# A change to a kernel

A Trainium2 kernel in raw Bass. Each change is traced through the code before it is run; then its result is given, and at the end why.

## The inputs

From the reference program:

~~~python
D_MODEL = 1024
BATCH = 1
SEQ = 512
DEPTH = 1
CHUNK = 64
MAX_STREAM_CHUNKS = 64
POOL_WINDOWS = (2, 4, 8, 16)
POOL_GROUPS = len(POOL_WINDOWS)
D_POOL = D_MODEL // 2
POOL_GW = D_POOL // POOL_GROUPS
D_CONV = D_MODEL // 2
CONV_WIDTH = 31
N_HEADS = 8
QK_NOPE = 64
QK_ROPE = 32
V_HEAD = 64
Q_LORA = 384
KV_LORA = 256
ROPE_THETA = 10000.0
Q_BLOCK = 128
N_BRANCH = 3
OFF_CONV = D_POOL
OFF_Q = OFF_CONV + 2 * D_CONV
OFF_KV = OFF_Q + Q_LORA
OFF_KR = OFF_KV + KV_LORA
OFF_GATE = OFF_KR + QK_ROPE
D_IN = OFF_GATE + N_BRANCH * D_MODEL
IN_SPLITS = (OFF_CONV, OFF_Q, OFF_KV, OFF_KR, OFF_GATE)
N_EXPERTS = 16
N_GROUPS = 4
EXPERTS_PER_GROUP = N_EXPERTS // N_GROUPS
TOPK_GROUPS = 1
TOP_K = 2
D_EXPERT = 512
MOE_BLOCK = 128
D_PLE = 256
DEEPNORM_ALPHA = (2 * DEPTH) ** 0.25
DEEPNORM_BETA = (8 * DEPTH) ** -0.25
LN_EPS = 1e-5
RMS_EPS = 1e-6
DEPTH_2 = 2
N_EVEN = (DEPTH_2 + 1) // 2
N_ODD = DEPTH_2 // 2
ALPHA = (2 * DEPTH_2) ** 0.25
BETA = (8 * DEPTH_2) ** -0.25
def setup_inputs(seed=0):
    out = dict(first_inputs(seed))
    for name, value in second_inputs(seed + 1).items():
        if name != "x":
            out[name + "_2"] = value
    return out
def setup_inputs(seed=0):
    import zlib
    import numpy as np
    out = dict(_drawn_inputs(seed))
    spreads = {}
    factors = {'conv_ln_b': 3.173,
     'q_norm_g': 5.097,
     'kv_norm_g': 4.255,
     'ssm_conv_b_2': 8.0,
     'ssm_d_2': 3.714,
     'ssm_norm_g_2': 8.0,
     'ffn_conv_b_2': 8.0}
    for name, (base, spread) in spreads.items():
        noise = np.random.default_rng([zlib.crc32(name.encode()), seed]).standard_normal(out[name].shape)
        drawn = base * np.exp(spread * noise) if base else spread * noise
        out[name] = jnp.asarray(drawn.astype(out[name].dtype))
    for name, factor in factors.items():
        out[name] = (out[name] * factor).astype(out[name].dtype)
    return out
~~~

## The kernel

This version passes the check below. Parts that the changes do not touch are left out, as marked.

~~~python
from contextlib import ExitStack
import numpy as np
import concourse.bass as bass
from concourse import mybir
F32 = mybir.dt.float32
I32 = mybir.dt.int32
ALU = mybir.AluOpType
ACT = mybir.ActivationFunctionType
AX = mybir.AxisListType
P = 128
S = 512
D = 1024
C8 = D // P
NT = S // P
NS = 4
SLAB = 8
# ... lines 17 to 20 left out
EXPERTS, FE, TOPK = 16, 512, 2
NEEDED = EXPERTS + (TOPK * S - EXPERTS) // P
NB = (NEEDED + 1) // 2 * 2 + 2
MORE_ROUNDS = (NB - 4) // 2
LEAST = (TOPK * S // P + 1) // 2 * 2
ALPHA1 = 2.0 ** 0.25
ALPHA2 = 4.0 ** 0.25
SSM_H, SSM_P, SSM_N = 16, 64, 128
FOX_H = 16
FF = 2816
FT = FF // P
NEG = -1e30
# ... lines 33 to 43 stand in the diff
def starts(rows, k):
    out, at = {}, 0
    for row in rows:
        out[row[0]] = at
        at += row[k]
    return out, at
SLAB0, NSLABS = starts(STAGES, 1)
T0, _ = starts(STAGES, 2)
A0, _ = starts(AUX, 1)
# ... lines 53 to 58 left out
       ("lnf1_g", 8), ("lnf1_b", 8), ("dt_bias", 1), ("a_log", 1), ("b_f", 1), ("router_bias", 16),
       ("router", 128), ("w_dt", 128), ("w_f", 128), ("pool_w", 512)]
PAR0, NPAR = starts(PAR, 1)
CST = [("ident", 128), ("ones", 128), ("mean_p", 128), ("mean_d", 128), ("mask_fox", 128), ("mask_mla", 128), ("mask_ssd", 128), ("invcnt", 64),
       ("before", 128), ("iota", NB), ("tokens", 4),
       ("invfreq", 1), ("sign", 1), ("ln_eps", 1), ("rms_eps", 1), ("zero", 1), ("one", 1), ("halfpi", 1)]
# ... lines 65 to 70 stand in the diff
           DTV=29712, DTE=30224, ACS=30736, TK=31248)
FFN = dict(G=0, PAD=11264, T=13320, SUMS=24576, E=28672)
FOX = dict(QH=0, KH=8192, V=16384, O=20480, PTS=24576, QB=25856, VB=26880, F=27392)
ARENA = 32800
class Count:
    def __init__(self, sem):
        self.sem, self.n, self.i, self.per = sem, 0, None, 0
    def inc(self, ins):
        ins.then_inc(self.sem, 1)
        self.n += 1
    def now(self, back=0):
        return self.n - back if self.i is None else self.i * self.per + (self.n - self.first * self.per - back)
    def enter(self, i, per, first=0):
        self.i, self.per, self.base, self.first = i, per, self.n, first
# ... lines 85 to 87 left out
def lin(i, per, base):
    return base if i is None else i * per + base
def one(ap):
    return ap.rearrange("p o n -> p (o n)")
def build(nc, w_stream, x, p, positions, par, cst, sel16, x_tok, slot_tok, y_slots, out):
    with ExitStack() as ctx:
        def sb(name, cols, dt=F32):
            return ctx.enter_context(nc.sbuf_tensor(name, [P, cols], dt))
        def sem(name):
            return ctx.enter_context(nc.semaphore(name))
        ring = sb("ring", NS * SLAB * P)
        Xt, Rt, SQt = sb("X", C8 * S), sb("R", C8 * S), sb("SQ", C8 * S)
        X, R, SQ = (t[:, :].rearrange("p (c s) -> p c s", s=S) for t in (Xt, Rt, SQt))
        part = sb("part", NPAR)
        cstt = sb("cstt", NCST)
        STD, RSTD = sb("STD", S), sb("RSTD", S)
        stat = sb("stat", 64)
        arena = sb("arena", ARENA)
# ... lines 106 to 111 stand in the diff
        squares_added = sem("squares_added")
        constants_loaded, x_loaded = sem("constants_loaded"), [sem(f"x_loaded{h}") for h in range(2)]
        loaded, p_loaded, sel_loaded = sem("loaded"), sem("p_loaded"), sem("sel_loaded")
        dve_step, act_step = sem("dve_step"), sem("act_step")
        ln_centred, ln_rstd, ln_scaled = sem("ln_centred"), sem("ln_rstd"), sem("ln_scaled")
        ln_squared, ln_done = sem("ln_squared"), sem("ln_done")
        r_centred, r_squared, r_sums, r_mean2, r_var, r_std, r_scaled, x_done = (
            sem(n) for n in ("r_centred", "r_squared", "r_sums", "r_mean2", "r_var", "r_std", "r_scaled", "x_done"))
        conv_in, pads_zero, pool_mixed, rope_q, k_rope, k_rope_in = (
            sem("conv_in"), sem("pads_zero"), sem("pool_mixed"), sem("rope_q"), sem("k_rope"), sem("k_rope_in"))
        att_q, att_v, att_masked, att_max, att_nm, att_rs, att_prob = (
            sem(n) for n in ("att_q", "att_v", "att_masked", "att_max", "att_nm", "att_rs", "att_prob"))
        merged, resid = sem("merged"), sem("resid")
        routed, xtok_sent, slots_known, experts_known, ints, table_zero, table_set, table_read = (
            sem(n) for n in ("routed", "xtok_sent", "slots_known", "experts_known", "ints", "table_zero", "table_set",
                             "table_read"))
        tok_sum, y_filled = sem("tok_sum"), sem("y_filled")
        xg_loaded, yo_sent = [sem(f"xg_loaded{n}") for n in range(2)], [sem(f"yo_sent{n}") for n in range(2)]
        yg_loaded = [sem(f"yg_loaded{n}") for n in range(2 * NT)]
        sc_in, sc_y, xbc_conv, xbc_done, dt_e, dt_ln, a_neg, dt_ready = (
            sem(n) for n in ("sc_in", "sc_y", "xbc_conv", "xbc_done", "dt_e", "dt_ln", "a_neg", "dt_ready"))
        ssd_dx, ssd_prev, ssd_l, ssd_e, ssd_m, ssd_d, ssd_u, dte = (
            sem(n) for n in ("ssd_dx", "ssd_prev", "ssd_l", "ssd_e", "ssd_m", "ssd_d", "ssd_u", "dte"))
        ffn_conv, ffn_g, ffn_silu = sem("ffn_conv"), sem("ffn_g"), sem("ffn_silu")
        st_prod, st_copy, st_sum, st_out, st_weights, st_inputs = (
            sem(n) for n in ("st_prod", "st_copy", "st_sum", "st_out", "st_weights", "st_inputs"))
        f_e, f_ln, f_cum, f_rows, f_ones = (sem(n) for n in ("f_e", "f_ln", "f_cum", "f_rows", "f_ones"))
        out_done = sem("out_done")
# ... lines 140 to 147 left out
        def ar(at, n, w=S, rows=slice(0, P)):
            return arena[rows, at:at + n * w].rearrange("p (c s) -> p c s", s=w)
        ident, ones, mean_p, mean_d = cm("ident"), cm("ones"), cm("mean_p"), cm("mean_d")
        _m, _o, _s, _x, _f = MIX, MOE, SSM, FOX, FFN
# ... lines 152 to 155 left out
        CQ, CKV, KT = ar(_m["CQ"], 3), ar(_m["CKV"], 2), ar(_m["KT"], 2)
# ... lines 157 to 159 left out
        XG, XST, YO = ar(_o["XG"], 2, D), ar(_o["XST"], 2 * C8, P), ar(_o["YO"], 2, D)
        SGB, ACTB, ACTT = (arena[:, _o[n]:_o[n] + S] for n in ("SGB", "ACTB", "ACTT"))
        PG, XTK, YG, MT = ar(_o["PG"], 8), ar(_o["XTK"], 4, D), ar(_o["YG"], 2 * NT, D), ar(_o["MT"], 4, D)
        PLE = ar(_o["PLE"], 2)
        SEL, AFF, CMP, RANK, KEEP, GSC, WTOK = (
            arena[:, _o["SEL"] + a:_o["SEL"] + b] for a, b in
            ((0, 128), (128, 256), (256, 512), (512, 576), (576, 640), (640, 656), (656, 720)))
        DEST, DTMP, CNT, BEND, BSTART, BCMP, BEXP = (
            arena[:, _o["SEL"] + a:_o["SEL"] + b] for a, b in
            ((720, 784), (784, 848), (848, 912), (912, 928), (928, 944), (944, 944 + 16 * NB),
             (944 + 16 * NB, 944 + 17 * NB)))
        RTMP = arena[:, _o["SEL"] + 944 + 17 * NB:_o["SEL"] + 944 + 17 * NB + MORE_ROUNDS]
        RCNT = arena[:, _o["SEL"] + 960 + 17 * NB:_o["SEL"] + 961 + 17 * NB]
        MISC = _o["SEL"] + 961 + 17 * NB
        DMM, DWT, KIN = arena[:, MISC:MISC + 8], arena[:, MISC + 8:MISC + 16], arena[:, MISC + 16:MISC + 80]
        DI, TOKI, BEI, ROUNDS, IDX, ZI = (
# ... lines 176 to 197 stand in the diff
        DTB = ar(_s["DT"], 6)
        DT, DTE, ACS, TK = (arena[:, _s[n]:_s[n] + S] for n in ("DTV", "DTE", "ACS", "TK"))
        IN1, IN2, XA = R[:, 0:2], R[:, 2:4], R[:, 4:8]
        CHP, XP = ar(_s["T"], 2, 514), ar(_s["T"] + 1028, 4, 515)
        FIRST = ar(_s["DT"], 4)
        EB, LB, MB, CSB = R[:, 0:2], R[:, 2:4], R[:, 4:6], R[:, 6:8]
        G, FP, TF = ar(_f["G"], FT), ar(_f["PAD"], 4, 514), ar(_f["T"], 4)
        H = S // 2
        SUMS = {stage: arena[:, at:at + 4096].rearrange("p (b q n) -> p b q n", b=2, q=4)
                for stage, at in (("s_in", _s["SUMS"]), ("up0", _f["SUMS"]), ("up1", _f["SUMS"]))}
        PROD = {stage: arena[:, at:at + H] for stage, at in (("s_in", _s["CB"]), ("up0", _f["E"]), ("up1", _f["E"]))}
        TS = SQt[:, :].rearrange("p (q k s) -> p q k s", q=4, k=4)
        XE = Xt[:, :].rearrange("p (k o s) -> p k o s", o=2, s=S)
        PLAIN = {"s_in": 0, "up0": 2, "up1": 2}
# ... lines 212 to 220 left out
        def st_at(kind, stage, p, n, i=None):
            per, each = dict(prod=(7, 2), copy=(3, 0), sum=(2, 0), out=(3, 2), weights=(1, 0))[kind]
            plain = PLAIN[stage]
            base = ST[stage][kind] + each * plain + per * (p - plain) + n
# ... lines 225 to 227 left out
        def pair_block(slab, q, k):
            at = ((slab + q // 2) % NS) * SLAB * P + (4 * (q % 2) + k) * P
# ... lines 230 to 244 left out
        NORMS = {}
        total = dict(centred=0, n=0, scaled=0, squared=0)
        def norm(name, c, src, dst, g, b, eps, fn=ACT.Identity, sq=SQ):
            last = {"ln2": A0["mout"]}.get(name, 0) + C8 - 1
            index = sum(m["summed"] for m in NORMS.values()) + 1
# ... lines 250 to 266 left out
        HALF = (slice(0, H), slice(H, S))
# ... lines 268 to 278 left out
        def norm_done(name, k=None):
            return NORMS[name]["scaled"] + (NORMS[name]["c"] if k is None else k + 1)
        def conv_gate_tile(m):
            return T0["branch"] + 32 + (m if m < 2 else 2 * m)
        def conv_proj_tile(m):
            return T0["branch"] + 32 + (2 + m if m < 2 else 2 * m + 1)
        block = ctx.enter_context(nc.Block())
        def m_ready(eng, t, i=None, per=0):
            eng.wait_ge(m_full, lin(i, per, t + 1))
        def a_ready(eng, t, i=None, per=0):
            eng.wait_ge(a_full, lin(i, per, t + 1))
        def m_read(eng, t, i=None, per=0):
# ... lines 291 to 296 stand in the diff
            return bank[4 + t % 4]
        @block.sync
        def _(sp):
            sp.dma_start(cstt[:, :], cst).then_inc(constants_loaded, 16)
            for h in range(2):
                sp.dma_start(X[:, 4 * h:4 * h + 4], x[h * S:(h + 1) * S].rearrange("(c p) s -> p c s", p=P))\
                    .then_inc(x_loaded[h], 16)
            sp.dma_start(part[:, :], par).then_inc(loaded, 16)
            sp.dma_start(KR.bitcast(I32), positions).then_inc(loaded, 16)
            def load(slab, row, i=None, per=0):
                if slab >= NS:
                    sp.wait_ge(slab_used, lin(i, per, slab - NS + 1))
                src = w_stream[row] if isinstance(row, int) else w_stream[bass.ds(row, 1)].rearrange("o p n -> p (o n)")
                sp.dma_start(ring[:, (slab % NS) * SLAB * P:(slab % NS + 1) * SLAB * P], src)\
                    .then_inc(slab_full[slab % NS], 16)
            def run(first, last, back):
                rounds = (last - first) // NS
                with sp.Fori(0, rounds) as i:
                    for slab in range(first, first + NS):
                        load(slab, i * NS + (slab - back), i, NS)
                for slab in range(first + rounds * NS, last):
                    load(slab, slab - back)
# ... lines 319 to 346 stand in the diff
                    sp.dma_start(out[k * P:(k + 1) * P, HALF[h]], X[:, k, HALF[h]]).then_inc(out_done, 16)
            sp.wait_ge(out_done, 2 * 16 * C8)
        @block.tensor
        def _(pe):
            st = dict(n=0, b=0, pending=False)
            def weights(width=1, i=None, per=0):
                if st["b"] == 0:
                    slab = st["n"]
                    pe.wait_ge(slab_full[slab % NS], lin(i, 16 * per // NS, 16 * (slab // NS + 1)))
                    st["pending"] = slab > 0
                at = ((st["n"] % NS) * SLAB + st["b"]) * P
                st["b"] += width
                if st["b"] == SLAB:
                    st["b"], st["n"] = 0, st["n"] + 1
                return ring[:, at:at + width * P]
            def signal(ins, final=None):
                if final is not None:
                    ins.then_inc(final, 1)
                elif st["pending"]:
                    ins.then_inc(slab_used, 1)
                    st["pending"] = False
            def tile(t, rhs, i=None, per_t=0, per_s=0, norm=None, ready=None, width=S, within=None):
                if t >= 4:
                    m_read(pe, t - 4, i, per_t)
                for k, r in enumerate(rhs):
# ... lines 372 to 376 left out
                    mm = pe.matmul(mbank(t)[:, 0:width], w, r, start=(k == 0), stop=(k == len(rhs) - 1))
# ... lines 378 to 380 left out
            def loop(rounds, tiles, slabs, body):
                n0 = st["n"]
# ... lines 383 to 386 left out
            def stats(name, waits=(), between=None):
# ... lines 388 to 391 left out
                if n["ln"]:
# ... lines 393 to 395 left out
                    for k, v in enumerate(src):
# ... lines 397 to 400 left out
                        mm = pe.matmul(abank(t)[:, :], ones, v, start=(k == 0), stop=(k == len(src) - 1))
# ... lines 402 to 408 left out
                for k in range(c):
# ... lines 410 to 413 left out
                    mm = pe.matmul(abank(t)[:, :], ones, n["sq"][:, k], start=(k == 0), stop=(k == c - 1))
# ... lines 415 to 445 left out
            def four_by_halves(t0, name, first, second):
                n0 = st["n"]
                for h in range(2):
                    for j in range(4):
                        t, slab = t0 + j, n0 + j
# ... lines 451 to 453 left out
                        for k in range(C8):
                            if j == 0:
                                pe.wait_ge(*done(name, h, k))
                            at = ((slab % NS) * SLAB + k) * P
                            mm = pe.matmul(mbank(t)[:, HALF[h]], ring[:, at:at + P], X[:, k, HALF[h]],
# ... lines 459 to 468 left out
            def attention(name):
# ... lines 470 to 481 left out
                def values(h, i=None):
# ... lines 483 to 485 left out
                    for n, blocks in enumerate((((0, 0), (1, 0), (2, 0), (3, 0)), ((1, 1), (2, 1), (3, 1)),
                                                ((2, 2), (3, 2), (3, 3)))):
                        a_read(pe, t + n - 4, i, per)
                        for m, (q, k) in enumerate(blocks):
                            tr = pe.transpose(abank(t + n)[:, m * P:(m + 1) * P],
# ... lines 491 to 494 left out
                    for k, at in enumerate((0, 512, 896, 1152)):
                        if k < 3:
                            a_read(pe, t + k, i, per)
                        mm = pe.matmul(abank(t + 3)[0:64, k * P:S], a["VB"][:, 4 * (h % 2) + k, :],
# ... lines 499 to 525 left out
            for k in range(2):
                w = weights(4)
                for t in range(NT):
                    mm = pe.matmul(mbank(T0["uv"] + t)[:, :], CKV[:, k, t * P:(t + 1) * P], w,
# ... lines 530 to 541 left out
            def branch(i):
# ... lines 543 to 559 left out
            def route(q):
# ... lines 561 to 563 left out
                for k in range(C8):
                    if q in (0, 2):
                        pe.wait_ge(*done("ln1", q // 2, k))
                    mm = pe.matmul(abank(t)[:, 16 * q:16 * q + 16], X[:, k, q * P:(q + 1) * P],
# ... lines 568 to 570 left out
            def x_by_token():
                for q in range(NT):
                    for half in range(2):
                        t = A0["xtok1"] + 2 * q + half
                        a_read(pe, t - 4)
                        for j in range(4):
                            tr = pe.transpose(abank(t)[:, j * P:(j + 1) * P], X[:, 4 * half + j, q * P:(q + 1) * P],
                                              ident)
                        tr.then_inc(a_full, 1)
# ... lines 580 to 588 left out
            for m in range(4, C8):
                tile(T0["pg"] + m, Xr)
                if m == 5:
                    t = A0["count"]
                    pe.wait_ge(routed, 1)
                    a_read(pe, t - 4)
                    for q in range(NT):
                        for r in range(q + 1):
                            pe.matmul(abank(t)[:, 16 * q:16 * q + 16], cm("before") if r == q else ones,
                                      KIN[:, 16 * r:16 * r + 16], start=(r == 0), stop=(r == q))
                    for r in range(NT):
# ... lines 600 to 642 stand in the diff
            up(0, 1)
# ... lines 644 to 660 stand in the diff
            for k in range(C8):
                t = A0["mout"] + k
                a_read(pe, t - 4)
                for q in range(NT):
                    pe.wait_ge(tok_sum, q + 1)
                    tr = pe.transpose(abank(t)[:, q * P:(q + 1) * P], MT[:, q, k * P:(k + 1) * P], ident)
                tr.then_inc(a_full, 1)
            stats("ln2", [(resid, 1)])
            t = A0["dt"]
            a_read(pe, t - 4)
            for k in range(C8):
                pe.wait_ge(ln_done, norm_done("ln2", k))
                mm = pe.matmul(abank(t)[0:16, :], pmat("w_dt", k, 16), X[:, k], start=(k == 0), stop=(k == C8 - 1))
            mm.then_inc(a_full, 1)
            def seven_products(stage, norm):
                n0, plain, t0 = st["n"], PLAIN[stage], ST[stage]["inputs"]
# ... lines 677 to 683 left out
                def eight_products():
                    for h in range(2):
                        for n in range(4):
                            slab = n0 + 2 * (n // 2)
# ... lines 688 to 692 left out
                            for k in range(C8):
# ... lines 694 to 696 left out
                                mm = pe.matmul(st_bank(stage, n)[:, HALF[h]], pair_block(slab, q, k // 2),
# ... lines 698 to 704 left out
                def pair(p, i, first=False):
                    slab = n0 + 2 * p
                    def total(q, k):
                        return SUMS[stage][:, p % 2, q, k * P:(k + 1) * P]
                    def product(out, w, v, start, used=0, normed=False, between=None):
                        for k in range(4):
# ... lines 711 to 714 left out
                            mm = pe.matmul(out, w(k), v(k), start=start and k == 0, stop=k == 3,
# ... lines 716 to 755 left out
            def sout_first(n):
# ... lines 757 to 761 left out
                for k in range(C8):
                    mm = pe.matmul(mbank(t)[:, :], weights(1), YY[:, k], start=(k == 0), stop=(n < 4 and k == C8 - 1))
                    signal(mm, m_full if n < 4 and k == C8 - 1 else None)
            def sout_more(m, g):
                t = T0["sout"] + 4 + m
                for k in range(4):
                    w = weights(1)
                    pe.wait_ge(ln_done, norm_done(f"grms{g}", k))
                    mm = pe.matmul(mbank(t)[:, :], w, YY[:, 8 + 4 * g + k], start=False, stop=(g == 1 and k == 3))
# ... lines 771 to 774 left out
            for n, src in enumerate((ACS, DT, DTE)):
                for c in range(NT):
                    tr = pe.transpose(abank(t)[:, 64 * n + 16 * c:64 * n + 16 * c + 16],
# ... lines 778 to 781 left out
            for g in range(2):
                t = A0["btok"] + g
                a_read(pe, t - 4)
                for c in range(NT):
                    tr = pe.transpose(abank(t)[:, c * P:(c + 1) * P], XBC[:, 8 + g, c * P:(c + 1) * P], ident)
                tr.then_inc(a_full, 1)
            for c in range(NT):
                for g in range(2):
                    t = A0["xtok"] + 2 * c + g
                    a_read(pe, t - 4)
                    for j in range(4):
                        tr = pe.transpose(abank(t)[:, j * P:(j + 1) * P], XBC[:, 4 * g + j, c * P:(c + 1) * P], ident)
                    tr.then_inc(a_full, 1)
            for g in range(2):
                t = A0["cb"] + g
                a_read(pe, t - 4)
                for c in range(NT):
                    cs = slice(c * P, (c + 1) * P)
                    mm = pe.matmul(abank(t)[:, cs], XBC[:, 8 + g, cs], XBC[:, 10 + g, cs], start=True, stop=True)
# ... lines 801 to 821 left out
            for j in range(C8):
# ... lines 823 to 833 left out
                for c in range(NT):
                    cs = slice(c * P, (c + 1) * P)
                    for h in (2 * j, 2 * j + 1):
                        r = slice(64 * (h % 2), 64 * (h % 2) + 64)
                        mm = pe.matmul(abank(t)[r, cs], XDT[:, c, h * 64:h * 64 + 64], MB[:, h % 2, cs],
                                       start=True, stop=(c == 0))
                    for h in (2 * j, 2 * j + 1):
                        r = slice(64 * (h % 2), 64 * (h % 2) + 64)
                        f = slice((h % 8) * 64, (h % 8) * 64 + 64)
                        if c:
                            mm = pe.matmul(abank(t)[r, cs], SQ[:, 2 * (c - 1) + h // 8, f], CSB[:, h % 2, cs],
# ... lines 845 to 889 left out
        def _(act):
# ... lines 891 to 1034 left out
            with act.Fori(0, 2) as i:
                for m in range(C8):
# ... lines 1037 to 1039 left out
                    act.activation(MSG[:, m % 2], mbank(t)[:, :], ACT.Sigmoid,
                                   bias=part[:, bass.ds(i * 8 + (PAR0["b_gate"] + m), 1)]).then_inc(m_out[t % 4], 1)
            def conv_gate(m):
                t = conv_gate_tile(m)
                m_read(act, conv_proj_tile(m - 2) if m >= 2 else T0["branch"] + 29 + 2 * m)
                m_ready(act, t)
                act.activation(MSG[:, m % 2], mbank(t)[:, :], ACT.Sigmoid, bias=pc("b_gate", 16 + m))\
                    .then_inc(m_out[t % 4], 1)
# ... lines 1048 to 1053 left out
            act.activation(AFF[:, 0:64], abank(t)[:, 0:64], ACT.Sigmoid).then_inc(a_out[t % 4], 1)
            for q in range(NT):
                for half in range(2):
                    t = A0["xtok1"] + 2 * q + half
                    a_ready(act, t)
                    act.activation(XTK[:, q, half * S:(half + 1) * S], abank(t)[:, :], ACT.Copy)\
                        .then_inc(a_out[t % 4], 1)
            for n in range(4, 8):
                a_read(act, A0["xtok1"] + n)
            act.dma_start(x_tok.rearrange("(q p) d -> p q d", p=P), XTK).then_inc(xtok_sent, 16)
            for m in range(C8):
                t = T0["pg"] + m
                m_ready(act, t)
# ... lines 1067 to 1089 stand in the diff
            silu(1)
            finish(0)
            silu(2)
            finish(1)
            silu(3)
            finish(2)
            rounds = rounds_to_run(act)
            with act.Fori(0, rounds) as i:
                silu(4, i)
# ... lines 1099 to 1108 stand in the diff
                a_ready(act, t)
                act.activation(b[0:16, 0], abank(t)[0:16, :], ACT.Identity, bias=pc(bias, 0, slice(0, 16)))\
                    .then_inc(a_out[t % 4], 1)
            def log1p_exp(b, n):
                act.wait_ge(dt_ln, 2 * n + 1)
# ... lines 1114 to 1117 left out
            def to_ends():
                act.wait_ge(dte, 1)
                for c in range(NT):
                    last = ACS[0:16, (c + 1) * P - 1:(c + 1) * P]
# ... lines 1122 to 1124 left out
            def copies(stage, p, i=None):
                a, e, b, c = (st_bank(stage, n)[:, 0:H] for n in range(4))
                act.wait_ge(st_prod, st_at("prod", stage, p, 1, i))
                act.activation(b, a, ACT.Copy).then_inc(st_copy, 1)
                act.wait_ge(st_prod, st_at("prod", stage, p, 2, i))
                act.activation(PROD[stage], e, ACT.Copy).then_inc(st_copy, 1)
                act.wait_ge(st_prod, st_at("prod", stage, p, 3, i))
                act.activation(c, b, ACT.Copy).then_inc(st_copy, 1)
# ... lines 1133 to 1266 left out
        def _(dve):
# ... lines 1268 to 1270 left out
            def norm_dve(name):
                n = NORMS[name]
                t = A0[name]
                if n["ln"]:
                    a_ready(dve, t)
                    for k in range(n["c"]):
                        ins = dve.scalar_tensor_tensor(out=n["src"][:, k], in0=abank(t)[:, :],
# ... lines 1278 to 1337 left out
            def add_up(k):
                if k:
                    sync()
                    ins = dve.tensor_tensor(SQ[:, 0], R[:, 0] if k == 1 else SQ[:, 0], R[:, k], ALU.add)
# ... lines 1342 to 1372 left out
            def residual_norm(name):
# ... lines 1374 to 1378 left out
                def shift(m):
                    if name == "lnm0" and m >= 4:
                        ins = dve.tensor_tensor(base(m), base(m), abank(t0)[:, :], ALU.subtract)
                    else:
                        ins = dve.scalar_tensor_tensor(out=base(m), in0=base(m), scalar=alpha, in1=abank(t0)[:, :],
# ... lines 1384 to 1400 left out
                def add_square(m, h):
# ... lines 1402 to 1404 left out
                    ins = dve.tensor_tensor(SUMSQ[:, cs], SUMSQ[:, cs], square_of(m)[:, cs], ALU.add)
# ... lines 1406 to 1416 left out
                def centre(h):
                    t, cs = t0 + 1 + 2 * h, HALF[h]
                    for k in range(C8):
                        ins = dve.tensor_tensor(R[:, k, cs], R[:, k, cs], abank(t)[:, 0:H], ALU.subtract)
# ... lines 1421 to 1659 left out
            for q in range(NT):
                c = slice(16 * q, 16 * q + 16)
                ins = dve.scalar_tensor_tensor(out=DEST[:, c], in0=BSTART, scalar=float(P), in1=abank(t)[:, c],
# ... lines 1663 to 1665 left out
            ins.then_inc(a_out[t % 4], 1)
            sync()
            a_read(dve, t)
            dve.tensor_scalar(BEI, BEXP, float(EXPERTS - 1), None, ALU.min).then_inc(experts_known, 1)
# ... lines 1670 to 1681 left out
                    step.inc(dve.scalar_tensor_tensor(out=CMP[:, 64 * n + 16 * q:64 * n + 16 * q + 16], in0=DEST[:, c],
                                                      scalar=DMM[:, 4 * n + q:4 * n + q + 1], in1=WTOK[:, c],
                                                      op0=ALU.is_equal, op1=ALU.mult))
            sync()
            step.inc(dve.tensor_reduce(DWT, CMP[:, 0:128].rearrange("p (q e) -> p q e", e=16), AX.X, ALU.add))
# ... lines 1687 to 1710 stand in the diff
                half_out(b - 1, i)
            x_evacuate(0)
            x_evacuate(1)
            product(0)
            block_of_slots(1)
            block_of_slots(2)
            block_of_slots(3)
            rounds = rounds_to_run(dve)
# ... lines 1719 to 1727 stand in the diff
                m_ready(dve, t)
                dve.tensor_tensor(PG[:, m], PG[:, m], mbank(t)[:, :], ALU.mult).then_inc(m_out[t % 4], 1)
                m_read(dve, t)
                step.inc(dve.scalar_tensor_tensor(out=R[:, m], in0=X[:, m], scalar=ALPHA1, in1=PG[:, m],
                                                  op0=ALU.mult, op1=ALU.add))
            def token_outputs(q):
                for n in range(2):
                    dve.wait_ge(yg_loaded[2 * q + n], 16)
                    y, w = YG[:, 2 * q + n], DWT[:, 4 * n + q:4 * n + q + 1]
                    if n == 0:
                        step.inc(dve.tensor_scalar(MT[:, q], y, w, None, ALU.mult))
# ... lines 1739 to 1748 left out
            for k in range(C8):
# ... lines 1750 to 1753 left out
                dve.tensor_tensor(R[:, k], R[:, k], abank(t)[:, :], ALU.add).then_inc(a_out[t % 4], 1)
# ... lines 1755 to 1840 left out
            for q in range(6):
                shared_sums("s_in", 12 + q, XP[:, 2 * (q % 2) + 1, 3 + H:3 + S])
                tiles_ready("s_in", 12 + q)
                for t in (2 * q, 2 * q + 1):
# ... lines 1845 to 1848 left out
                    for j in (2, 1, 0):
                        sync()
                        ins = dve.scalar_tensor_tensor(out=XA[:, t % 4], in0=XP[:, t % 4, j:j + S],
# ... lines 1852 to 1996 left out
        def _(pool):
            def attention(name):
                a = ATT[name]
                def copies(h, i=None):
# ... lines 2001 to 2004 left out
                    pool.wait_ge(att_q, lin(i, 2, a["h0"] + h + 1))
                    if h >= 2 or i is not None:
                        pool.wait_ge(a_full, lin(i, 8, A0[name] + 4 * (h - 2) + 4))
                    at = h * 64 if i is None else None
                    v = a["V"][:, :, at:at + 64] if i is None else a["V"][:, :, bass.ds(i * 128 + h * 64, 64)]
                    pool.tensor_copy(a["VB"][:, 4 * (h % 2):4 * (h % 2) + 4, :], v).then_inc(att_v, 1)
                    pool.wait_ge(att_v, lin(i, 2, a["h0"] + h + 1))
# ... lines 2012 to 2028 left out
            for n in range(2 * NT):
                pool.indirect_dma_start(slot_tok, bass.IndirectOffsetOnAxis(ap=DI[:, n:n + 1], axis=0),
                                        TOKI[:, n % NT:n % NT + 1], None).then_inc(table_set, 16)
            pool.wait_ge(table_set, 16 * 2 * NT)
            pool.dma_start(IDX, slot_tok.rearrange("(b p) o -> p (b o)", p=P), allow_slow_non_contiguous=True)\
# ... lines 2034 to 2049 stand in the diff
                    pool.indirect_dma_start(YG[:, g], None, y_slots.rearrange("b p d -> (b p) d"),
                                            bass.IndirectOffsetOnAxis(ap=DI[:, 4 * n + q:4 * n + q + 1], axis=0))\
                        .then_inc(yg_loaded[g], 16)
            pool.wait_ge(a_full, A0["ln2"])
            pool.dma_start(SEL16[0:16, :], sel16).then_inc(sel_loaded, 16)
            pool.wait_ge(xbc_done, 12)
            for h in range(SSM_H):
                pool.wait_ge(ssd_u, h + 1)
                if h >= 2:
                    a_ready(pool, pair_tile(h // 2 - 1))
# ... lines 2060 to 2083 left out
def _stream(a):
# ... lines 2085 to 2116 left out
    for at in (0, 4 * D, 3 * D):
# ... lines 2118 to 2127 left out
    def ffn(i):
        up = a["ffn_w_up_2"][i]
        r = []
        for m in range(FT):
            r += _pair(up, m * P, FF + m * P)
        return r + _last_again(_tiles(a["ffn_w_down_2"][i]))
    b += ffn(0)
# ... lines 2135 to 2141 stand in the diff
        out[n // SLAB, :, n % SLAB] = x
    return out.reshape(rows, P, SLAB * P)
def _params(a):
    part = np.zeros((P, NPAR), np.float32)
    def put(name, v):
        part[:v.shape[0], PAR0[name]:PAR0[name] + v.shape[1]] = v
# ... lines 2148 to 2173 left out
    def rows(w):
# ... lines 2175 to 2227 left out
~~~

## The check

Each version is built for the chip and then run in the instruction-level simulator with its race detector on. The run must end, and the outputs must be finite and agree with the reference within bounds. A version can fail by a data race, a semaphore race, a deadlock, NaN or inf, wrong values, a read of memory that it has not written, or a refusal by the build. The simulator fills memory that was never written with NaN and refuses most reads of bytes that still belong to an earlier tile.

## Change 1, to the kernel above

~~~diff
--- before.py
+++ after.py
@@ -33,11 +33,11 @@
 TWO_PI = 2.0 * np.pi
 MAGIC = 1.5 * 2.0 ** 23
 STAGES = [("in", 19, 19), ("uq", 3, 8), ("uk", 1, 4), ("uv", 1, 4), ("att", 0, 4 * HEADS1),
-          ("branch", 36, 48), ("wout", 12, 12), ("pg", 8, 8), ("moe", 12 * NB, 4 * NB), ("pp", 2, 8),
+          ("branch", 36, 48), ("wout", 12, 12), ("pg", 8, 8), ("pp", 2, 8),
           ("s_in", 44, 0), ("sout", 20, 16), ("up0", 44, 0), ("down0", 33, 12), ("fqk", 16, 16), ("fv", 8, 8),
           ("fatt", 0, 4 * FOX_H), ("fout", 12, 12), ("up1", 44, 0), ("down1", 33, 12)]
 AUX = [("ln_in", 2), ("qrms", 1), ("kvrms", 1), ("poolw", 4), ("att", 4 * HEADS1), ("convln", 2), ("ln1", 5),
-       ("route", 1), ("xtok1", 8), ("count", 1), ("moe", 4 * NB + 3), ("mout", 8), ("ln2", 2),
+       ("route", 1), ("xtok1", 8), ("count", 1), ("mout", 8), ("ln2", 2),
        ("dt", 1), ("acst", 1), ("btok", 2), ("xtok", 8), ("cb", 2),
        ("state", 6), ("head", 25), ("grms1", 1), ("lnm0", 5), ("lnf0", 5), ("f", 1),
        ("fatt", 4 * FOX_H), ("lnm1", 5), ("lnf1", 5)]
@@ -65,6 +65,7 @@
 CST0, NCST = starts(CST, 1)
 MIX = dict(ZB=0, ZP=6144, UP=8320, PW=10432, CQ=11488, CKV=13024, KT=14048, KR=15072, COS=15584,
            SIN=16096, QH=16608, KH=20704, V=24800, RT=26848, QB=27872, VB=28896, PTS=29408, SG=30688, MG=16608)
+ES = 12
 MOE = dict(XG=0, XST=2048, YO=4096, SGB=6144, ACTB=6656, ACTT=7168, PG=7680, XTK=11776, SEL=15872, MT=17920,
            YG=22016, PLE=31712)
 SSM = dict(ZS=0, XBC=4096, Y=10240, SUMS=14336, T=18432, BT=18432, XDT=19456, ONE=23568, CB=25616, DT=26640,
@@ -106,6 +107,9 @@
         bank = [ctx.enter_context(nc.psum_tensor(f"bank{i}", [P, S], F32)) for i in range(8)]
         slab_full = [sem(f"slab_full{i}") for i in range(NS)]
         slab_used = sem("slab_used")
+        e_full, e_used = [sem(f"e_full{i}") for i in range(ES)], sem("e_used")
+        e_mfull, e_afull, x_index = sem("e_mfull"), sem("e_afull"), sem("x_index")
+        e_mout, e_aout = [sem(f"e_mout{i}") for i in range(4)], [sem(f"e_aout{i}") for i in range(4)]
         m_full, a_full = sem("m_full"), sem("a_full")
         m_out = [sem(f"m_out{i}") for i in range(4)]
         a_out = [sem(f"a_out{i}") for i in range(4)]
@@ -176,22 +180,24 @@
             arena[:, MISC + a:MISC + b].bitcast(I32) for a, b in
             ((80, 88), (88, 92), (92, 92 + NB), (92 + NB, 93 + NB), (93 + NB, 94 + 2 * NB),
              (94 + 2 * NB, 95 + 3 * NB)))
+        LAST = 3
         def gate_tile(b):
-            return T0["moe"] + (4 * b - 2 if b else 0)
-        def down_tile(b):
-            return T0["moe"] + (4 * b + 4 if b < NB - 1 else 4 * NB - 2)
+            return 4 * b - 2 if b else 0
+        def down_tile(b, last=False):
+            return 4 * b + (2 if last else 4)
         def xt_tile(b):
-            return A0["moe"] + (4 * b - 1 if b >= 2 else 3 * b)
+            return 4 * b - 1 if b >= 2 else 3 * b
         def actt_tile(b):
-            return A0["moe"] + 4 * b + 6
+            return 4 * b + 6
+        def up_slab(b):
+            return 12 * b - 4 if b else 0
+        def down_slab(b, last=False):
+            return 12 * b + (8 if last else 16)
+        ERING = arena[:, _o["MT"]:_o["MT"] + ES * SLAB * P]
+        XIDX = arena[:, MISC + 95 + 3 * NB:MISC + 97 + 3 * NB].bitcast(I32)
         def rounds_to_run(eng):
             eng.wait_ge(experts_known, 1)
             return eng.value_load(ROUNDS[0:1, 0:1], min_val=(LEAST - 4) // 2, max_val=MORE_ROUNDS - 1)
-        def count_skipped(eng, rounds, counts):
-            with eng.Fori(rounds, MORE_ROUNDS) as i:
-                for s, each, base in counts:
-                    eng.wait_ge(s, i * each + base)
-                    eng.sem_inc(s, each)
         ZS, XBC, BT, CBS = ar(_s["ZS"], 8), ar(_s["XBC"], 12), ar(_s["BT"], 2), ar(_s["CB"], 2)
         XDT, DX, SEL16 = ar(_s["XDT"], 4, 1024), R[:, 0:6], arena[:, _s["ONE"]:_s["ONE"] + 2048]
         YY = ar(_s["Y"], 16)
@@ -291,6 +297,14 @@
             eng.wait_ge(m_out[t % 4], lin(i, per // 4, t // 4 + 1))
         def a_read(eng, t, i=None, per=0):
             eng.wait_ge(a_out[t % 4], lin(i, per // 4, t // 4 + 1))
+        def em_ready(eng, t, i=None):
+            eng.wait_ge(e_mfull, lin(i, 8, t + 1))
+        def ea_ready(eng, t, i=None):
+            eng.wait_ge(e_afull, lin(i, 8, t + 1))
+        def em_read(eng, t, i=None):
+            eng.wait_ge(e_mout[t % 4], lin(i, 2, t // 4 + 1))
+        def ea_read(eng, t, i=None):
+            eng.wait_ge(e_aout[t % 4], lin(i, 2, t // 4 + 1))
         def mbank(t):
             return bank[t % 4]
         def abank(t):
@@ -319,28 +333,34 @@
             for slab in range(NS):
                 load(slab, slab)
             sp.dma_start(PLE, p.rearrange("(c p) s -> p c s", p=P)).then_inc(p_loaded, 16)
-            m0 = SLAB0["moe"]
+            m0 = SLAB0["pp"]
             run(NS, m0, 0)
             def expert(b, i=None, k=0):
                 col = BEI[0:1, b:b + 1] if i is None else BEI[0:1, bass.ds(i * 2 + k, 1)]
                 return sp.value_load(col, min_val=0, max_val=EXPERTS - 1)
-            def loads(b, e, part_, at, i=None):
-                for j in range(8 if part_ == "up" else 4):
-                    row = e * 12 + (m0 + j + (0 if part_ == "up" else 8))
-                    load(m0 + at + j, row, i, 24)
+            def loads(e, slab0, n, row0, i=None):
+                for j in range(n):
+                    slab = slab0 + j
+                    if slab >= ES:
+                        sp.wait_ge(e_used, lin(i, 24, slab - ES + 1))
+                    row = e * 12 + (m0 + row0 + j)
+                    sp.dma_start(ERING[:, (slab % ES) * SLAB * P:(slab % ES + 1) * SLAB * P],
+                                 w_stream[bass.ds(row, 1)].rearrange("o p n -> p (o n)"))\
+                        .then_inc(e_full[slab % ES], 16)
             rounds = rounds_to_run(sp)
-            loads(0, expert(0), "up", 0)
+            loads(expert(0), up_slab(0), 8, 0)
             for b in (1, 2, 3):
-                loads(b, expert(b), "up", 12 * b - 4)
-                loads(b - 1, expert(b - 1), "down", 12 * b + 4)
+                loads(expert(b), up_slab(b), 8, 0)
+                loads(expert(b - 1), down_slab(b - 1), 4, 8)
+            back = -12 * EXPERTS
+            for slab in range(m0, m0 + NS):
+                load(slab, slab - back)
             with sp.Fori(0, rounds) as i:
                 for b in (4, 5):
-                    loads(b, expert(b, i, b), "up", 12 * b - 4, i)
-                    loads(b - 1, expert(b - 1, i, b - 1), "down", 12 * b + 4, i)
-            before = m0 + 44
-            count_skipped(sp, rounds, [(slab_full[n], 6 * 16, 16 * ((before - n + NS - 1) // NS)) for n in range(NS)])
-            loads(NB - 1, expert(3, rounds, 3), "down", 12 * NB - 4)
-            run(SLAB0["pp"], NSLABS, 12 * (NB - EXPERTS))
+                    loads(expert(b, i, b), up_slab(b), 8, 0, i)
+                    loads(expert(b - 1, i, b - 1), down_slab(b - 1), 4, 8, i)
+            loads(expert(LAST, rounds, LAST), down_slab(LAST, True), 4, 8, rounds)
+            run(m0 + NS, NSLABS, back)
             for h in range(2):
                 for k in range(C8):
                     sp.wait_ge(*done("lnf1", h, k))
@@ -600,43 +620,56 @@
                         mm = pe.matmul(abank(t)[:, 64:80], ones, KIN[:, 16 * r:16 * r + 16],
                                        start=(r == 0), stop=(r == NT - 1))
                     mm.then_inc(a_full, 1)
-            def wide(t, lhs, i=None):
-                m_read(pe, t - 4, i, 8)
+            def wide(t, lhs, slab0, i=None):
+                if t >= 4:
+                    em_read(pe, t - 4, i)
                 for k, w_ in enumerate(lhs):
-                    w = weights(4, i, 24)
-                    mm = pe.matmul(mbank(t)[:, :], w_, w, start=(k == 0), stop=(k == len(lhs) - 1))
-                    signal(mm, m_full if k == len(lhs) - 1 else None)
+                    slab = slab0 + k // 2
+                    if k % 2 == 0:
+                        pe.wait_ge(e_full[slab % ES], lin(i, 32, 16 * (slab // ES + 1)))
+                    at = (slab % ES) * SLAB * P + (k % 2) * S
+                    mm = pe.matmul(bank[t % 4][:, :], w_, ERING[:, at:at + S], start=(k == 0), stop=(k == len(lhs) - 1))
+                    if k % 2 == 0 and slab > 0:
+                        mm.then_inc(e_used, 1)
+                mm.then_inc(e_mfull, 1)
             def x_transposes(b, i=None):
                 pe.wait_ge(xg_loaded[b % 2], lin(i, 16, 16 * (b // 2 + 1)))
                 for n in range(3):
                     t = xt_tile(b) + n
-                    a_read(pe, t - 4, i, 8)
+                    if t >= 4:
+                        ea_read(pe, t - 4, i)
                     for j in range(3 * n, min(3 * n + 3, C8)):
                         tr = pe.transpose(abank(t)[:, (j - 3 * n) * P:(j - 3 * n + 1) * P],
                                           XG[:, b % 2, j * P:(j + 1) * P], ident)
-                    tr.then_inc(a_full, 1)
+                    tr.then_inc(e_afull, 1)
             def act_transposes(b, i=None):
                 t = actt_tile(b)
-                m_read(pe, gate_tile(b) + 1, i, 8)
-                a_read(pe, t - 4, i, 8)
+                em_read(pe, gate_tile(b) + 1, i)
+                ea_read(pe, t - 4, i)
                 for j in range(4):
                     tr = pe.transpose(abank(t)[:, j * P:(j + 1) * P], ACTB[:, j * P:(j + 1) * P], ident)
-                tr.then_inc(a_full, 1)
+                tr.then_inc(e_afull, 1)
             def up(b, half, i=None):
                 if half == 0:
                     for n in range(3):
-                        a_read(pe, xt_tile(b) + n, i, 8)
-                wide(gate_tile(b) + half, [XST[:, C8 * (b % 2) + k] for k in range(C8)], i)
-            def down(b, i=None):
-                a_read(pe, actt_tile(b), i, 8)
+                        ea_read(pe, xt_tile(b) + n, i)
+                wide(gate_tile(b) + half, [XST[:, C8 * (b % 2) + k] for k in range(C8)], up_slab(b) + 4 * half, i)
+            def down(b, i=None, last=False):
+                ea_read(pe, actt_tile(b), i)
                 for half in range(2):
-                    wide(down_tile(b) + half, [ACTT[:, k * P:(k + 1) * P] for k in range(4)], i)
+                    wide(down_tile(b, last) + half, [ACTT[:, k * P:(k + 1) * P] for k in range(4)],
+                         down_slab(b, last) + 2 * half, i)
             def block_of_slots(b, i=None):
                 up(b, 0, i)
                 act_transposes(b - 1, i)
                 x_transposes(b + 1, i)
                 up(b, 1, i)
                 down(b - 1, i)
+            for m in range(4, C8):
+                m_read(pe, T0["pg"] + m)
+            for n in range(5, C8):
+                a_read(pe, A0["xtok1"] + n)
+            a_read(pe, A0["count"])
             x_transposes(0)
             up(0, 0)
             x_transposes(1)
@@ -644,17 +677,14 @@
             block_of_slots(1)
             block_of_slots(2)
             block_of_slots(3)
-            n0 = st["n"]
             rounds = rounds_to_run(pe)
             with pe.Fori(0, rounds) as i:
                 block_of_slots(4, i)
                 block_of_slots(5, i)
-            assert st["n"] == n0 + 24 and st["b"] == 0
-            st["n"] = n0 + 24 * MORE_ROUNDS
-            count_skipped(pe, rounds, [(m_full, 8, T0["moe"] + 14), (a_full, 8, A0["moe"] + 18),
-                                       (slab_used, 24, SLAB0["moe"] + 43)])
-            act_transposes(NB - 1)
-            down(NB - 1)
+            act_transposes(LAST, rounds)
+            down(LAST, rounds, True)
+            for n in range(4):
+                em_read(pe, down_tile(LAST, True) - 2 + n, rounds)
             pe.wait_ge(p_loaded, 16)
             for m in range(C8):
                 tile(T0["pp"] + m, [PLE[:, k] for k in range(2)])
@@ -1067,23 +1097,21 @@
                 act.activation(PG[:, m], mbank(t)[:, :], ACT.Sigmoid).then_inc(m_out[t % 4], 1)
             def silu(b, i=None):
                 t = gate_tile(b)
-                if b or i is not None:
-                    m_read(act, gate_tile(b - 1) + 1, i, 8)
-                m_ready(act, t, i, 8)
-                act.activation(SGB, mbank(t)[:, :], ACT.Silu).then_inc(m_out[t % 4], 1)
-            def finish(b, i=None, rounds=None):
+                if b:
+                    em_read(act, gate_tile(b - 1) + 1, i)
+                em_ready(act, t, i)
+                act.activation(SGB, bank[t % 4][:, :], ACT.Silu).then_inc(e_mout[t % 4], 1)
+            def finish(b, i=None, last=False):
                 t = actt_tile(b)
-                a_ready(act, t, i, 8)
-                act.activation(ACTT, abank(t)[:, :], ACT.Copy).then_inc(a_out[t % 4], 1)
-                t = down_tile(b)
-                if b >= 2 or i is not None:
-                    act.wait_ge(yo_sent[b % 2], lin(i, 16, 16 * (b // 2)) if b >= 2 else i * 16)
-                m_ready(act, t, i, 8)
-                act.activation(YO[:, b % 2, 0:S], mbank(t)[:, :], ACT.Copy).then_inc(m_out[t % 4], 1)
-                m_read(act, t, i, 8)
-                m_read(act, t + 1, i, 8)
-                if rounds is not None:
-                    i, b = rounds, 3
+                ea_ready(act, t, i)
+                act.activation(ACTT, abank(t)[:, :], ACT.Copy).then_inc(e_aout[t % 4], 1)
+                t = down_tile(b, last)
+                if b >= 2:
+                    act.wait_ge(yo_sent[b % 2], lin(i, 16, 16 * (b // 2)))
+                em_ready(act, t, i)
+                act.activation(YO[:, b % 2, 0:S], bank[t % 4][:, :], ACT.Copy).then_inc(e_mout[t % 4], 1)
+                em_read(act, t, i)
+                em_read(act, t + 1, i)
                 dst = y_slots[b] if i is None else y_slots[bass.ds(i * 2 + b, 1)].rearrange("o p d -> p (o d)")
                 act.dma_start(dst, YO[:, b % 2]).then_inc(yo_sent[b % 2], 16)
             silu(0)
@@ -1099,10 +1127,7 @@
                 finish(3, i)
                 silu(5, i)
                 finish(4, i)
-            count_skipped(act, rounds, [(m_out[t % 4], 2, t // 4 + 1) for t in (gate_tile(3), down_tile(2))] +
-                          [(a_out[actt_tile(2) % 4], 2, actt_tile(2) // 4 + 1),
-                           (yo_sent[0], 16, 32), (yo_sent[1], 16, 16)])
-            finish(NB - 1, None, rounds)
+            finish(LAST, rounds, True)
             norm_act("ln2")
             def log1p_in(b, src_tile, bias):
                 t = A0[src_tile]
@@ -1687,24 +1712,24 @@
             def x_evacuate(b, i=None):
                 for n in range(3):
                     t = xt_tile(b) + n
-                    a_ready(dve, t, i, 8)
+                    ea_ready(dve, t, i)
                     w = min(3, C8 - 3 * n)
                     at = C8 * (b % 2) + 3 * n
                     dve.tensor_copy(XST[:, at:at + w], abank(t)[:, 0:w * P].rearrange("p (k s) -> p k s", s=P))\
-                        .then_inc(a_out[t % 4], 1)
+                        .then_inc(e_aout[t % 4], 1)
             def product(b, i=None):
                 t = gate_tile(b) + 1
-                m_read(dve, t - 1, i, 8)
-                m_ready(dve, t, i, 8)
-                if b or i is not None:
-                    a_ready(dve, actt_tile(b - 1), i, 8)
-                dve.tensor_tensor(ACTB, mbank(t)[:, :], SGB, ALU.mult).then_inc(m_out[t % 4], 1)
-            def half_out(b, i=None):
-                t = down_tile(b) + 1
+                em_read(dve, t - 1, i)
+                em_ready(dve, t, i)
+                if b:
+                    ea_ready(dve, actt_tile(b - 1), i)
+                dve.tensor_tensor(ACTB, bank[t % 4][:, :], SGB, ALU.mult).then_inc(e_mout[t % 4], 1)
+            def half_out(b, i=None, last=False):
+                t = down_tile(b, last) + 1
                 if b >= 2:
                     dve.wait_ge(yo_sent[b % 2], lin(i, 16, 16 * (b // 2)))
-                m_ready(dve, t, i, 8)
-                dve.tensor_copy(YO[:, b % 2, S:D], mbank(t)[:, :]).then_inc(m_out[t % 4], 1)
+                em_ready(dve, t, i)
+                dve.tensor_copy(YO[:, b % 2, S:D], bank[t % 4][:, :]).then_inc(e_mout[t % 4], 1)
             def block_of_slots(b, i=None):
                 x_evacuate(b + 1, i)
                 product(b, i)
@@ -1719,9 +1744,7 @@
             with dve.Fori(0, rounds) as i:
                 block_of_slots(4, i)
                 block_of_slots(5, i)
-            count_skipped(dve, rounds, [(m_out[t % 4], 2, t // 4 + 1) for t in (gate_tile(3) + 1, down_tile(2) + 1)] +
-                          [(a_out[t % 4], 2, t // 4 + 1) for t in range(xt_tile(4), xt_tile(4) + 3)])
-            half_out(NB - 1)
+            half_out(LAST, rounds, True)
             def ple(m):
                 t = T0["pp"] + m
                 m_read(dve, T0["pg"] + m)
@@ -2034,16 +2057,28 @@
                 .then_inc(table_read, 16)
             pool.wait_ge(table_read, 16)
             pool.wait_ge(xtok_sent, 16)
-            for b in range(NB - 1):
+            def gather(b, i=None):
                 if b >= 2:
-                    a_ready(pool, xt_tile(b - 2) + 2)
-                    pool.wait_ge(xg_loaded[b % 2], 16 * (b // 2))
+                    ea_ready(pool, xt_tile(b - 2) + 2, i)
+                    pool.wait_ge(xg_loaded[b % 2], lin(i, 16, 16 * (b // 2)))
+                index = IDX[:, b:b + 1]
+                if i is not None:
+                    index = XIDX[:, b % 2:b % 2 + 1]
+                    pool.tensor_copy(index, IDX[:, bass.ds(i * 2 + b, 1)]).then_inc(x_index, 1)
+                    pool.wait_ge(x_index, i * 2 + (b - 4))
+                    pool.engine_nop()
                 pool.indirect_dma_start(XG[:, b % 2], None, x_tok,
-                                        bass.IndirectOffsetOnAxis(ap=IDX[:, b:b + 1], axis=0))\
+                                        bass.IndirectOffsetOnAxis(ap=index, axis=0))\
                     .then_inc(xg_loaded[b % 2], 16)
+            for b in range(5):
+                gather(b)
+            rounds = rounds_to_run(pool)
+            with pool.Fori(0, rounds) as i:
+                gather(5, i)
+                gather(6, i)
             pool.wait_ge(y_filled, 16)
             for n in range(2):
-                pool.wait_ge(yo_sent[n], 16 * ((NB + 1 - n) // 2))
+                pool.wait_ge(yo_sent[n], lin(rounds, 16, 32))
             for q in range(NT):
                 for n in range(2):
                     g = 2 * q + n
@@ -2135,7 +2170,7 @@
     fox = a["fox_w_in_2"][0]
     b += _tiles(fox, 0, 2 * D) + _wide(fox[:, 2 * D:3 * D], 512) + _last_again(_tiles(a["fox_w_out_2"][0]))
     b += ffn(1)
-    rows = NSLABS - 12 * (NB - EXPERTS)
+    rows = NSLABS + 12 * EXPERTS
     assert len(b) == rows * SLAB, (len(b), rows * SLAB)
     out = np.empty((rows, P, SLAB, P), np.float32)
     for n, x in enumerate(b):
~~~

### Trace

1. The diff, in order.
 - STAGES and AUX lose their `moe` rows, so `pp` follows `pg` directly in T0 and SLAB0, and `mout` follows `count`.
 - `ES = 12`. New semaphores `e_full[12]`, `e_used`, `e_mfull`, `e_afull`, `x_index`, `e_mout[4]`, `e_aout[4]`.
 - Tile and slab helpers become expert-local. `ERING` sits in the arena at `MT`, `XIDX` in the MISC area. `count_skipped` is removed.
 - `em_ready`, `ea_ready`, `em_read`, `ea_read` are added.
 - SP: expert loads go to `ERING` on `e_full`/`e_used`. Four ring loads for `pp` are inserted before the `Fori`, and the rest follow it.
 - PE: `wide` reads `ERING`. Drains of the m and a tiles are added before the experts and drains of the last expert tiles after them.
 - ACT and DVE: same work on the new semaphores, last block 3 at offset `rounds`.
 - Pool: gathers 5 and 6 run in a loop through `XIDX`.
 - `rows` becomes `NSLABS + 12 * EXPERTS`.

2. Constants. NEEDED = 16 + 1008//128 = 23, so NB = 24//2*2 + 2 = 26 and MORE_ROUNDS = 11. LEAST = 9//2*2 = 8, so `rounds` has a minimum of (8-4)//2 = 2. The loop body therefore runs at least twice.

3. Do the expert tile numbers match PE issue order? m tiles: block 0 makes 0,1; block 1 makes 2,3 then 4,5; block 2 makes 6,7,8,9; block 3 makes 10 to 13; the loop makes 14 to 21; then +8 per round. The last `down_tile(3, True)` = 14, +8·rounds. a tiles: 0–2, 3–5, 6, 7–9, 10, 11–13, 14, 15–17, then loop 18 to 25, and last 18 + 8·rounds. Both sequences have no gap, and the wait values `t+1 + 8i` agree with them.

4. Does the expert ring count? Slabs: up0 is 0–7, up1 8–15, down0 16–19, up2 20–27, down1 28–31, up3 32–39, down2 40–43, loop 44–67, last 44–47 + 24·rounds. Per round 24 slabs is two trips of 12, so `e_full` gains 32 per slot, as `lin(i, 32, ...)` says. `e_used` is raised by the first matmul of each slab above 0. A load of slab s waits for s-11 increments, which means that slab s-11 was begun and slab s-12 finished. SP and PE take slabs in the same order. The expert ring is sound.

5. Arena overlap. `ERING` covers 17920 to 17920 + 12·1024 = 30208, which is MT (17920–22016) and YG (22016–30208) exactly; PLE starts at 31712. SP loads only after `experts_known`. YG is gathered only after the `yo_sent` totals, which follow the last expert matmuls; MT is written from YG. `XIDX`: MISC = 15872 + 961 + 442 = 17275, and +173 gives 17448 to 17450, below 17920. No byte is shared while live.

6. Does the Pool index copy order? `gather(5, i)` waits for `xg_loaded[1]` at 32 + 16i, so the gather that last used that column has landed. The copy then raises `x_index`, and the wait is 2i+1 for b=5 and 2i+2 for b=6. One increment precedes each wait, so the value is met by exactly that copy. The XG slot is guarded by `ea_ready(xt_tile(b-2)+2)`, 14 + 8i for b=5. This closes.

7. The inserted ring loads: `for slab in range(m0, m0 + NS): load(slab, slab - back)`, with m0 = SLAB0["pp"] and NS = 4. `load` does `sp.wait_ge(slab_used, lin(i, per, slab - NS + 1))`. The four waits are m0-3, m0-2, m0-1 and m0. Question: can `slab_used` reach m0 at that place in SP's queue?

8. Who raises `slab_used`? In `weights`, beginning a slab sets `st["pending"] = slab > 0`; `signal` then attaches one increment to a matmul and clears the flag. So each begun slab except slab 0 contributes at most one, and the count after beginning slab s is s. The removed code agrees: `(slab_used, 24, SLAB0["moe"]+43)` was the value after four blocks had begun slabs up to moe+43. Some PE helpers that index the ring directly are partly left out; they must keep the same count, since a higher one would let SP overwrite a slab still being read.

9. After `pg`, the last slab begun is m0-1, so `slab_used` stands at m0-1. The new `wide` does not call `weights` or `signal`; it raises only `e_used` and `e_mfull`. Thus no expert work moves `slab_used`. The first three inserted loads pass (m0-3, m0-2, m0-1). The fourth, slab m0+3, asks for m0, which needs the first matmul of slab m0.

10. When does PE begin slab m0? At `tile(T0["pp"] + m, ...)`, printed after the `pe.Fori`, after `act_transposes(LAST, rounds)`, `down(LAST, rounds, True)` and the `em_read` drains. PE queues run in order, so it must first finish the loop.

11. What does the PE loop need? `up(4, 0, i)` at i=0 waits for `e_full[44 % 12]` = `e_full[8]` at 16·(44//12 + 1) = 64. The loads into slot 8 before SP's loop are slabs 8, 20, 32, giving 48. Slab 44 is issued only inside SP's `Fori`, after the blocked load. SP waits for PE's `pp` matmul and PE waits for SP's slab 44: a cycle. With at least 2 rounds the loop cannot be skipped, and `down(LAST)` needs a later SP load as well.

12. Could another engine break it? Every printed `slab_used` increment is on PE; the `sem_inc` in the removed `count_skipped` is gone. No other engine issues `ERING` loads. SP's DMA waits are on the issuing sequencer, as the Trainium skill's DMA page says, so later SP instructions do not overtake the wait.

13. Remaining places. ACT and DVE waits for tiles 14 and above simply stall behind PE. Pool's last gathers stall on `e_afull`. `yo_sent` for both parities ends at 32 + 16·rounds (blocks 0,2 and 1,3 plus one each per round, the last block odd), where the parity of LAST+2·rounds is 1: even gets 0, 2, then 4 per round, while odd gets 1, then 3 per round, then the last. That is 32 + 16·rounds for each, so the wait is right.

14. Forecast. The counting in the expert part holds, but the fourth early `pp` load demands a release that only a later `pp` matmul gives. The stall is on every schedule and precedes any output, so a hang is expected.

Verdict before the run: it deadlocks (chance of passing: 3 in 100).

### Result

The version deadlocked.

~~~text
DeadlockException: Deadlock detected!
simulate(): machine quiescent with 39 timeline(s) still parked — deadlock:
  core 0 I-12901: parked on SemWait { wait: SyncWait { sync_type: semaphore, id: 119, ant_name: Some("e_afull"), wait_mode: sem_ge_reg, wait_value: None, wait_reg: Some("Pool_tmp_12367") }, receive_overhead_ns: 8 }
  core 0 I-2470: parked on SemWait { wait: SyncWait { sync_type: semaphore, id: 113, ant_name: Some("e_full8"), wait_mode: sem_ge_reg, wait_value: None, wait_reg: Some("PE_tmp_2467") }, receive_overhead_ns: 29 }
  core 0 I-543: parked on SemWait { wait: SyncWait { sync_type: semaphore, id: 104, ant_name: Some("slab_used"), wait_mode: sem_ge_imm, wait_value: Some(80), wait_reg: None }, receive_overhead_ns: 0 }
  core 0 I-6457: parked on SemWait { wait: SyncWait { sync_type: semaphore, id: 118, ant_name: Some("e_mfull"), wait_mode: sem_ge_reg, wait_value: None, wait_reg: Some("Activation_tmp_6454") }, receive_overhead_ns: 8 }
[cut]
~~~

## Trying a fix

Steps 7 to 11 found this. Instruction I-543 waits for `slab_used` at 80, which is `m0`, in the fourth early load; I-2470 waits on `e_full8` for the expert slab queued behind it. Only three early loads have releases before `pp`, so the fourth must follow the expert loads.

~~~diff
--- before.py
+++ after.py
@@ -354,5 +354,5 @@
                 loads(expert(b - 1), down_slab(b - 1), 4, 8)
             back = -12 * EXPERTS
-            for slab in range(m0, m0 + NS):
+            for slab in range(m0, m0 + NS - 1):
                 load(slab, slab - back)
             with sp.Fori(0, rounds) as i:
@@ -361,5 +361,5 @@
                     loads(expert(b - 1, i, b - 1), down_slab(b - 1), 4, 8, i)
             loads(expert(LAST, rounds, LAST), down_slab(LAST, True), 4, 8, rounds)
-            run(m0 + NS, NSLABS, back)
+            run(m0 + NS - 1, NSLABS, back)
             for h in range(2):
                 for k in range(C8):
~~~

The early waits are now 77, 78 and 79, all reached in `pg`. `pp` needs only slabs 80 and 81, both loaded early, so PE can release slab 83's slot. The later `run` covers 253 slabs as 63 rounds of four and one remainder, with rows and slots unchanged. The remaining risk is a fault behind the deadlock: the `ERING` space or the auxiliary bank numbers, shifted by 107, may clash with left-out lines. Chance of passing: 80 in 100.

The patched version passed the check.

The run confirms that the cycle is gone and shows no clash of banks or of `ERING` space; it was the simulator's run, and the patched version was not run on a chip. The patch cures the fault. It gives up one of the four early ring loads: slab 83, which belongs to `s_in`, now follows the last expert loads. Both hunks are needed, since the second keeps slab 83 from being skipped. The printed lines show no other place to mend.

## Why change 1 failed

The rule comes from the code: an in-order queue cannot pass a wait whose increment depends on its own later work. Before the change the expert blocks took their slabs from the same ring through `weights` and `signal`, and SP issued loads in the order of use, so no wait needed a slab that SP issued after it. A chip (not run) would hang too: nothing else raises either semaphore, and the Trainium skill's page on debugging hangs lists unsatisfiable waits as a cause.

The trace in hindsight. Steps 7 to 11 decided it, and they hold. Step 13's forecast that ACT and Pool stall behind PE also agrees with the printed `e_mfull` and `e_afull` waits. Steps 1 and 14 name the early loads wrongly: `pp` has two slabs, 80 and 81, and the other two, 82 and 83, are the first slabs of `s_in`. The wait for 80 is the same under either name.

Step 8 rested partly on left-out lines, the helpers that index the ring directly; the failing run's park supports its count. Because PE stopped at the head of its first round there, that run did not reach the last-block counts in step 13. By the counts, `e_afull` stands at 18 at that point, so Pool passes gathers 5 and 6 of its first round and parks at 22 in the second. The patched version ran to the end and passed, so the last-block counts of step 13 and the copy order of step 6 then met the check over all the rounds that it ran.

To carry over. When a prefetch moves ahead of a loop on an issuing queue, work out the release count each moved load waits for. Check that the consumer reaches that count without anything the same queue issues later.
